# A change to a kernel

A Trainium2 kernel in raw Bass. Each change is traced through the code before it is run; then its result is given, and at the end why.

## The inputs

From the reference program:

~~~python
D_MODEL = 1024
BATCH = 1
SEQ = 512
DEPTH = 2
GRID_W = 64
CTX_LEN = 256
CONV_DIM = 512
CONV_K = 31
ML_HEADS = 4
ML_HEAD_DIM = 128
ML_DIM = ML_HEADS * ML_HEAD_DIM
ML_CHUNK = 128
MLA_HEADS = 8
QK_NOPE = 64
QK_ROPE = 32
V_HEAD = 64
Q_LORA = 768
KV_LORA = 256
ROPE_THETA = 10000.0
ROPE_FREQ = QK_ROPE // 4
MLA_SCALE = (QK_NOPE + QK_ROPE) ** -0.5
Q_BLOCK = 128
D_FF = 4 * D_MODEL
N_BRANCH = 3
LN_EPS = 1e-5
COLS = (2 * CONV_DIM, 3 * ML_DIM, ML_DIM, 4 * ML_HEADS, Q_LORA, KV_LORA, QK_ROPE, N_BRANCH * D_MODEL)
IN_SPLITS = tuple(int(s) for s in np.cumsum(COLS)[:-1])
N_IN = int(sum(COLS))
OFF_GIF = COLS[0] + COLS[1] + COLS[2]
DEPTH_2 = 1
PLE_DIM = 256
D_MIX = D_MODEL
W_GRP = D_MIX // 4
N_HEADS_GRP = 4
HEAD_DIM = W_GRP // N_HEADS_GRP
GMLP_CHUNK = 128
RGLRU_CONV = 4
RGLRU_C = 8.0
HGRN_CHUNK = 64
POOL_WINDOWS = (2, 4, 8, 16)
D_FF_2 = 2816
FFN_CONV = 3
EPS = 1e-6
COLS_A = 2 * W_GRP
COLS_B = 2 * W_GRP
COLS_C = 4 * W_GRP
COLS_D = W_GRP
OFF_B = COLS_A
def setup_inputs(seed=0):
    out = dict(first_inputs(seed))
    for name, value in second_inputs(seed + 1).items():
        if name != "x":
            out[name + "_2"] = value
    return out
def setup_inputs(seed=0):
    import zlib
    import numpy as np
    out = dict(_drawn_inputs(seed))
    spreads = {}
    factors = {'ctx': 6.951,
     'c_ctx': 6.052,
     'b_mod': 5.621,
     'b_dw': 8.0,
     'conv_norm_g': 8.0,
     'conv_norm_b': 8.0,
     'mlstm_norm_g': 8.0,
     'q_norm_g': 8.0,
     'w_uq': 8.0,
     'kv_norm_g': 8.0,
     'w_ukv': 3.712,
     'w_mla_out': 3.668,
     'b_out': 8.0,
     'b1': 8.0,
     'b2': 8.0,
     'norm1_g_2': 3.866,
     'a_ln_g_2': 128.163,
     'a_ln_b_2': 125.559,
     'b_ba_2': 154.335,
     'b_bx_2': 58.915,
     'c_norm_g_2': 86.627,
     'norm2_g_2': 13.272,
     'ffn_conv_b_2': 13.236,
     'norm3_g_2': 200.0,
     'final_g_2': 24.188,
     'a_bs_2': 17.13,
     'b_conv_b_2': 20.849,
     'd_scale_2': 13.355,
     'p_2': 8.0,
     'w_pe_2': 8.0,
     'w_pg_2': 8.0}
    for name, (base, spread) in spreads.items():
        noise = np.random.default_rng([zlib.crc32(name.encode()), seed]).standard_normal(out[name].shape)
        drawn = base * np.exp(spread * noise) if base else spread * noise
        out[name] = jnp.asarray(drawn.astype(out[name].dtype))
    for name, factor in factors.items():
        out[name] = (out[name] * factor).astype(out[name].dtype)
    return out
~~~

## The kernel

This version passes the check below. Parts that the changes do not touch are left out, as marked.

~~~python
from contextlib import ExitStack
import numpy as np
import concourse.bass as bass
from concourse import mybir
F32 = mybir.dt.float32
F32R = mybir.dt.float32r
I32 = mybir.dt.int32
ALU = mybir.AluOpType
ACT = mybir.ActivationFunctionType
AX = mybir.AxisListType
P = 128
D = 1024
KT = D // P
TX, TC = 512, 256
T = TX + TC
NTX, NT = TX // P, T // P
DEPTH = 2
ALPHA = (2 * DEPTH) ** 0.25
# ... lines 19 to 22 left out
MLA_HEADS, NOPE, ROPE, VH = 8, 64, 32, 64
PAIRS = MLA_HEADS // 2
# ... lines 25 to 34 left out
GROUP = P
SLOT = KT * GROUP
# ... lines 37 to 40 left out
LEAD = 2
# ... lines 42 to 45 left out
        self.sem, self.before = sem, 0
    def at(self, k):
        return self.before + k
# ... lines 49 to 51 left out
    def __init__(self, name, first, groups, loads, body, split, split_first, looped, kts=None):
        self.kts = kts or [KT] * body
        self.name, self.first, self.groups, self.loads, self.body = name, first, groups, loads, body
# ... lines 55 to 78 left out
        axis, half, k = d // (2 * f), d // f % 2, d % f
# ... lines 80 to 132 left out
        for name, src, at in tile:
# ... lines 134 to 139 left out
    first = a["w_mod"][0][:, 0:2 * D].reshape(KT, P, 2, KT, P).transpose(3, 1, 0, 2, 4)
# ... lines 141 to 152 left out
def plan_weights(core, a):
    runs, core.runs = [], {}
    def add(name, groups, loads, body=4, split=True, looped=True, kts=None):
        before = runs[-1] if runs else None
# ... lines 157 to 161 left out
        core.runs[name] = run
# ... lines 163 to 220 left out
    core.run_list = runs
    core.n_groups = runs[-1].first + runs[-1].groups
# ... lines 223 to 251 left out
    core.loaded = max(core.loaded, min(upto, core.n_groups))
# ... lines 253 to 266 left out
    at = order.index(q) - LEAD
    if isinstance(i, int) and i == 0 and at < 0:
        split = [r.first + g for r in core.run_list for g in range(r.groups) if r.split[g % r.body]]
        at = split.index(run.first + q) - LEAD
# ... lines 271 to 303 left out
def bodies(eng, n, before=0):
# ... lines 305 to 312 left out
    at = order.index(q) + LEAD
# ... lines 314 to 325 left out
def gemm(core, f, width=T):
    return bank(core, 2 * f, width)
def product(core, pe, run, i, q, use, f, high, low, kts=KT, width=T, first=True, last=True, m=P, ready=None, cuts=None, between=None, late=0, ks=None, done=True):
# ... lines 329 to 340 left out
        for a, b, at in cuts:
# ... lines 342 to 345 left out
        for a, b, at in cuts:
# ... lines 347 to 355 left out
        mm = with_low(k)
    for k in later:
        with_high(k)
        mm = with_low(k)
    if done:
        mm.then_inc((core.weights_used if done is True else done).sem, 1)
def paired_products(core, pe, run, q, use, f, high, low, ready, width=T, cuts=None, between=None):
# ... lines 363 to 368 left out
        for a, b, at in cuts:
# ... lines 370 to 373 left out
        for a, b, at in cuts:
# ... lines 375 to 384 left out
        mm = with_low(0, k)
# ... lines 386 to 391 left out
        if between is not None and k in between:
# ... lines 393 to 395 left out
        mm = with_low(1, k)
# ... lines 397 to 431 left out
        mm = part(0, 0, k, low, last=(k == KT - 1))
# ... lines 433 to 436 left out
        mm = part(1, 1, k, high, last=(k == behind - 1))
# ... lines 438 to 447 left out
def view(core, at, n, width=T):
    return core.arena[:, at:at + n * width].rearrange("p (f t) -> p f t", t=width)
A_QT, A_KT, A_VA, A_SIGO = 0, 3072, 6144, 9240
A_CONV = 12312
ARENA = 16452
R_CQ, R_CKV, R_GIF, RANKS = 0, 6 * T, 8 * T, 9 * T
# ... lines 454 to 468 left out
def col(core, name, k=0, n=1):
    return core.vec[:, core.cols[name] + k:core.cols[name] + k + n]
class FirstModulation:
    def __init__(self, core, a, near):
        self.core, self.source = core, a["first_modulation"]
# ... lines 474 to 476 left out
        self.sums = bank(core, 7, 4 * KT)
# ... lines 478 to 496 left out
    def turn_rows(self, pe, m):
        pe.wait_ge(self.copied.sem, self.copied.at(m + 1))
        pe.wait_ge(self.ready.sem, self.ready.at(m + 1))
        pe.matmul(self.sums[:, 4 * m:4 * m + 4], self.rows[:, m], self.pick, start=True, stop=True).then_inc(self.turned.sem, 1)
# ... lines 501 to 520 left out
    core.tokens_in = [core.flag(f"tokens_loaded{k}") for k in range(KT)]
    core.constants_in, core.vectors_in, cond_in = (core.flag(n + "_loaded") for n in ("constants", "vectors", "conditions"))
    core.cleared, cond_ready = core.flag("rows_cleared"), core.flag("conditions_ready")
    first = core.first = FirstModulation(core, a, near)
# ... lines 525 to 579 left out
        mm = pe.matmul(sums[:, 4 * pair:4 * pair + 4], rows(pair), core.cond_pick, start=True, stop=True)
# ... lines 581 to 587 left out
    for at in (8, 32):
# ... lines 589 to 595 left out
        self.core, self.high, self.low = core, high, low
# ... lines 597 to 629 left out
class Modulated(Features):
# ... lines 631 to 636 left out
    def make_high(self, act, tiles=range(KT), free=None):
        for k in tiles:
            if free is not None:
                free(k)
            for j, a, b in self.spans:
                ins = act.activation(self.high[:, k, a:b], self.core.x[:, k, a:b], ACT.Identity, scale=self.scale(k, j),
                                     bias=self.shift(k, j))
            ins.then_inc(self.high_made.sem, 1)
            if k in self.act_tiles:
                self.wait(act, k - 2)
                for j, a, b in self.spans:
                    ins = act.activation(self.tmp[:, k % 2, a:b], self.core.x[:, k, a:b], ACT.Identity, scale=self.scale(k, j),
                                         bias=self.shift(k, j))
                ins.then_inc(self.made_by_act.sem, 1)
    def make_low(self, dve, tiles=range(KT), free=None):
        for k in range(tiles[0], tiles[-1] + 2):
            if k in tiles and k not in self.act_tiles:
                if k >= 2:
                    self.wait(dve, k - 2)
                for j, a, b in self.spans:
                    ins = dve.tensor_scalar(self.tmp[:, k % 2, a:b], self.core.x[:, k, a:b], self.scale(k, j),
                                            self.shift(k, j), ALU.mult, ALU.add)
                ins.then_inc(self.made.sem, 1)
            if k > tiles[0]:
                self.low_part(dve, k - 1, free)
    def make_low_in_turn(self, dve, k):
        if k >= 2:
            self.wait(dve, k - 2)
        for j, a, b in self.spans:
            ins = dve.tensor_scalar(self.tmp[:, k % 2, a:b], self.core.x[:, k, a:b], self.scale(k, j), self.shift(k, j), ALU.mult,
                                    ALU.add)
        ins.then_inc(self.made.sem, 1)
# ... lines 669 to 694 left out
        mm = pe.matmul(out[:, a:b], core.ones[rows, :], partial[rows, a:b], start=True, stop=True)
# ... lines 696 to 702 left out
        self.rd, self.both = [slice(0, 4), slice(32, 36)], slice(0, 36)
GATES = T + 272
def project_stage(core, l, seam=None):
    nc, both = core.nc, l == 0
# ... lines 707 to 733 left out
        core.u.modulate(l, 0, 1, T, tmp, act_tiles=())
# ... lines 735 to 745 left out
    def _(sp):
        sp.wait_ge(used.sem, core.runs[f"conv{l}"].first + (2 if seam is None else 0))
# ... lines 748 to 822 left out
    def _(act):
# ... lines 824 to 854 left out
        for n, (name, g) in enumerate(order):
# ... lines 856 to 900 left out
            elif (name, g) == ("o", 3):
# ... lines 902 to 905 left out
                for j, (_, _, w, _, _) in enumerate(norms):
                    act.wait_ge(logged.sem, logged.at(j + 1))
                    act.activation(rstd[:, j, 0:w], rstd[:, j, 0:w], ACT.Exp, scale=-0.5).then_inc(rstd_step.sem, 1)
            if n == order.index(("o", 3)) + gates_after:
# ... lines 910 to 912 left out
                act.activation(logsig, logsig, ACT.Exp, scale=-1.0).then_inc(gate_step.sem, 1)
                act.wait_ge(gate_step.sem, gate_step.at(2))
                act.activation(logsig, logsig, ACT.Ln, bias=1.0).then_inc(gate_step.sem, 1)
            if (name, g) == ("qkv", 6):
                for step, k in enumerate((F_, B_, W_)):
                    act.wait_ge(args_ready.sem, args_ready.at(2 * step + 2))
                    act.activation(rows[gates.both, k, :], rows[gates.both, k, :], ACT.Exp).then_inc(row_exp.sem, 1)
                act.wait_ge(args_ready.sem, args_ready.at(8))
                act.activation(gates.mrow[gates.both, 6:12], gates.mrow[gates.both, 6:12], ACT.Exp).then_inc(row_exp.sem, 1)
# ... lines 922 to 929 left out
    def _(dve):
# ... lines 931 to 970 left out
        def gate_rows():
            maximum, mrow, rd, both_rows = gates.maximum, gates.mrow, gates.rd, gates.both
            step = [0]
            def row(ins):
                step[0] += 1
                ins.then_inc(row_step.sem, 1)
# ... lines 977 to 1009 left out
            args = lambda ins: ins.then_inc(args_ready.sem, 2)
# ... lines 1011 to 1070 left out
class SquareSum:
    def __init__(self, core, dve, tmp):
        self.nc, self.dve, self.tmp, self.total, self.step = core.nc, dve, tmp, core.square_sum, core.flag("square_step")
        self.nc.vector.memset(self.total, 0.0).then_inc(self.step.sem, 1)
    def add(self, x, n, before=0):
        self.dve.wait_ge(self.step.sem, self.step.at(2 * n + 1) + 2 * before)
        self.nc.vector.tensor_tensor(self.tmp, x, x, ALU.mult).then_inc(self.step.sem, 1)
        self.dve.wait_ge(self.step.sem, self.step.at(2 * n + 2) + 2 * before)
        self.nc.vector.tensor_tensor(self.total, self.total, self.tmp, ALU.add).then_inc(self.step.sem, 1)
class TokenScale:
    def __init__(self, core, rstd, half, squares, count=D, name="token"):
        self.core, self.rstd, self.half, self.squares, self.count = core, rstd, half, squares, count
        self.summed, self.logged, self.step = (core.flag(f"{name}_{n}") for n in ("summed", "logged", "step"))
    def sum(self, pe):
        total = self.core.flag("square_step")
        pe.wait_ge(total.sem, total.at(0))
        pe.matmul(self.squares, self.core.ones, self.core.square_sum, start=True, stop=True).then_inc(self.summed.sem, 1)
    def first_guess(self, act):
# ... lines 1089 to 1091 left out
        act.activation(self.rstd, self.rstd, ACT.Exp, scale=-0.5).then_inc(self.step.sem, 1)
# ... lines 1093 to 1106 left out
class Turning:
    def __init__(self, core, l):
        self.core, self.kt, self.va, self.gates = core, view(core, A_KT, 4), va_view(core), Gates(core)
# ... lines 1110 to 1120 left out
        copied, at = (self.s["k_copied"], i) if i < self.early else (self.s["v_copied"], 4)
# ... lines 1122 to 1133 left out
    def values(self, pe, h):
# ... lines 1135 to 1144 left out
        both = self.gates.both
# ... lines 1146 to 1152 left out
        both = self.gates.both
        self.core.nc.vector.tensor_copy(self.core.round_ones[both, :], self.core.ones[both, :]).then_inc(self.s["picks_ready"].sem, 1)
    def keep_totals(self, out, recip, recip_ctx):
        p = PAIRS - 1
# ... lines 1157 to 1162 left out
    def divide(self, pool, ctx):
        pool.wait_ge(self.s["inverted"].sem, self.s["inverted"].at(self.parts if ctx else 4))
        result, by = self.quotients[ctx]
        self.core.nc.gpsimd.tensor_tensor(result, result, by, ALU.mult).then_inc(self.s["divided"].sem, 1)
# ... lines 1167 to 1169 left out
def attention_stage(core, l):
    nc, both = core.nc, l == 0
# ... lines 1172 to 1174 left out
    kr_and_one, one_row = core.ranks[NOPE:QH + 1, R_GIF:R_GIF + T], core.ranks[QH:QH + 1, R_GIF:R_GIF + T]
    keys_of = [core.free[:, h * T:(h + 1) * T] for h in range(MLA_HEADS)]
    queries = [core.free[:, at:at + PAIRS * T].rearrange("p (f t) -> p f t", t=T) for at in (F_MLA, 8 * T)]
# ... lines 1178 to 1184 stand in the diff
    first, second = core.parts
    in_first_pair = [[first[:, j, :] for j in range(2)], [second[:, 0, :], core.query_part]]
    round_keys, round_queries = ([in_first_pair[kind] if p == 2 else in_ring[kind] for p in range(PAIRS)] for kind in range(2))
    in_parts = [p > 0 for p in range(PAIRS)]
    low_keys = [[first[:, 2 * p + j, :] for j in range(2)] for p in range(PAIRS)]
    low_queries = [[second[:, (PAIRS, 0)[j] + p, :] for j in range(2)] for p in range(PAIRS)]
# ... lines 1191 to 1194 left out
    recip_ctx = core.rope[:, 2 * TC:3 * TC]
    small_max = core.conv[:, SPARE + TX + P:SPARE + TX + P + 40]
    row_gap, last_totals = 32, bank(core, 6, TC)
# ... lines 1198 to 1200 left out
    s = {n: core.flag("at_" + n) for n in (
        "projected", "kr_step", "kr_rotated", "one_ready", "kr_copied", "raw_copied", "rope_step", "q_rotated", "even_copied", "odd_copied",
        "v_copied", "v_copied_by_act", "rounded", "rough_scored", "max_ready", "rows_turned", "rows_copied", "odd_rows_copied", "scored", "exp_ready",
        "added", "attended", "totaled", "result_copied", "totals_copied", "inverted", "divided", "query_low", "key_low")}
    roughs, scores, result, totals = [gemm(core, n) for n in range(2)], [bank(core, 6 + j, TX) for j in range(2)], bank(core, 4, TX), bank(core, 5, TX)
    ctx_results, rows = [bank(core, 4 if p + 1 < PAIRS else 0, TC) for p in range(PAIRS)], [bank(core, 3, TX), bank(core, 2, TX)]
# ... lines 1207 to 1215 left out
    last_use = {"qr0": ("rope", 0), "qr1": ("rope", 1), f"v{NT - 1}": ("kv", 1)} | {f"qn{p}": ("nope", p) for p in range(PAIRS)}
# ... lines 1217 to 1228 left out
    items = NT + 1 if both else NT
    steps_of = [(p, i) for p in range(PAIRS) for i in range(items)]
    units = [(j, r) for j in range(2) for r in range(NTX)] + ([(j, NTX) for j in range(2)] if both else [])
    units_of = {1: (0, 1), 2: (2, None), 3: (3, 4), 4: (5, None), 5: (6, 7), 6: (8, 9)} if both else {i: (2 * i - 2, 2 * i - 1) for i in range(1, 5)}
    row_sets, closings = (2, 2) if both else (1, 1)
    adds_of_pair = 2 * (items - 1)
    def unit_at(p, i, j):
        return units_of.get(i, (None, None))[j] if p + 1 < PAIRS else None
    def rough_at(p, u):
        return roughs[u % 2 if p else 0]
    def adds_until(p, i, j):
        return p * adds_of_pair + 2 * (max(i, 1) - 1) + j + 1
# ... lines 1241 to 1246 stand in the diff
    max_row = lambda p, j, a, b: (round_queries[p][j] if in_parts[p] else queries[j][:, p, :])[QH:QH + 1, a:b]
    inverse_at = {0: [(0, 0)], 2: [(0, 1)], 4: [(1, 0)]} if both else {1: [(0, 0)], 3: [(0, 1)]}
# ... lines 1249 to 1252 left out
    last_of = lambda p, ctx: p * items + (NT if ctx else NT - 1)
# ... lines 1254 to 1259 left out
    def _(pe):
# ... lines 1261 to 1307 left out
        def unit(p, u):
            j, r = units[u]
            n = p * len(units) + u
            if r in (0, NTX):
                pe.wait_ge(s["rounded"].sem, s["rounded"].at(4 * p + (2 * j + 2 if p else j + 3)))
            if n:
                pe.wait_ge(s["max_ready"].sem, s["max_ready"].at(n - 1 if p and u else n))
            if both and p and u == 1:
                for copied in (s["rows_copied"], s["odd_rows_copied"]):
                    pe.wait_ge(copied.sem, copied.at(row_sets * p))
            rough = rough_at(p, u)
            if r < NTX:
                for a, b in parts(T):
                    mm = pe.matmul(rough[:, a:b], round_queries[p][j][0:QH, r * P:(r + 1) * P], round_keys[p][j][0:QH, a:b],
                                   start=True, stop=True, skip_group_check=True)
            else:
                for c in range(NT - NTX):
                    mm = pe.matmul(rough[:, c * TC:(c + 1) * TC], round_queries[p][j][0:QH, TX + c * P:TX + (c + 1) * P],
                                   round_keys[p][j][0:QH, TX:T], start=True, stop=True, skip_group_check=True)
            mm.then_inc(s["rough_scored"].sem, 1)
        def turn_rows(p, ctx):
            pe.wait_ge(s["max_ready"].sem, s["max_ready"].at((p + 1) * len(units) if ctx else p * len(units) + 2 * NTX))
            for r in range(NTX, NT) if ctx else range(NTX):
                at = (r - NTX if ctx else r) * P
                mm = pe.matmul(rows[ctx][ctx * 64:ctx * 64 + row_gap + 1, at:at + P], small_max[:, r:r + row_gap + 1], core.ident,
                               start=True, stop=True, skip_group_check=True)
            mm.then_inc(s["rows_turned"].sem, 1)
# ... lines 1335 to 1380 left out
        def score(g, j):
            p, i = steps_of[g]
            if g:
                pe.wait_ge(s["exp_ready"].sem, s["exp_ready"].at(2 * g - 1 + j))
# ... lines 1385 to 1395 left out
            if i < NT:
                mm = scored_tile(scores[j], p, j, slice(i * P, (i + 1) * P), slice(0, TX))
            else:
                pe.wait_ge(copied.sem, copied.at(row_sets * p + 2))
                for x in range(NT - NTX):
                    mm = scored_tile(scores[j][:, x * TC:(x + 1) * TC], p, j, slice(TX + x * P, TX + (x + 1) * P), slice(TX, T))
            mm.then_inc(s["scored"].sem, 1)
        def total(p, ctx):
            n = p * closings + ctx
            pe.wait_ge(s["added"].sem, s["added"].at(adds_until(p, NT if ctx else NT - 1, 1)))
            last_ctx = ctx and p + 1 == PAIRS
# ... lines 1407 to 1410 left out
            for j in range(2):
                source, to = (ctx_sums[j], last_totals if last_ctx else totals[:, 0:TC]) if ctx else (sums[j], totals)
                mm = pe.matmul(to[j * VH:(j + 1) * VH, :], core.ones[:, 0:VH], source, start=True, stop=True, skip_group_check=True)
            mm.then_inc(s["totaled"].sem, 1)
        def attend(g):
            p, i = steps_of[g]
            n = p * closings
            pe.wait_ge(s["exp_ready"].sem, s["exp_ready"].at(2 * g + 2))
            if g == 0:
                pe.wait_ge(s["v_copied"].sem, s["v_copied"].at(3))
                pe.wait_ge(s["v_copied_by_act"].sem, s["v_copied_by_act"].at(3))
            if i < NT:
# ... lines 1423 to 1429 stand in the diff
                    pe.wait_ge(s["result_copied"].sem, s["result_copied"].at(n + 1))
                else:
                    pe.wait_ge(turning.s["k_copied"].sem, turning.s["k_copied"].at(turning.early))
# ... lines 1433 to 1439 stand in the diff
            first, second = unit_at(p, i, 0), unit_at(p, i, 1)
# ... lines 1441 to 1456 stand in the diff
            elif both and i == 0 and p:
                total(p - 1, 1)
            if g in mod_steps:
                b = mod_steps.index(g)
                if b:
                    if p + 1 < PAIRS:
# ... lines 1463 to 1469 left out
            if i == 0 and both:
                turn_rows(p, 1)
            if p + 1 == PAIRS and i in turn_at:
                if i == turn_at[0]:
                    for copied in (s["rows_copied"], s["odd_rows_copied"]):
                        pe.wait_ge(copied.sem, copied.at(row_sets * PAIRS))
                turning.keys(pe, i - 1)
# ... lines 1477 to 1483 stand in the diff
    @block.scalar
    def _(act):
        def raw_queries(r):
            projected(act, f"qr{r}")
            act.activation(raw[r][:, 0:wq], spot(f"qr{r}")[:, 0:wq], ACT.Copy, scale=MLA_SCALE).then_inc(s["raw_copied"].sem, 1)
# ... lines 1489 to 1499 stand in the diff
            act.activation(round_queries[p][j][0:QH, 0:wq], queries[j][0:QH, p, 0:wq], ACT.Copy).then_inc(s["rounded"].sem, 1)
        def rounded_keys(p, j):
# ... lines 1502 to 1508 left out
        def row_copy(p, ctx):
            act.wait_ge(s["rows_turned"].sem, s["rows_turned"].at(row_sets * p + ctx + 1))
            n, lo = (TC, TX) if ctx else (TX, 0)
            act.activation(max_row(p, 0, lo, lo + n), rows[ctx][ctx * 64:ctx * 64 + 1, 0:n], ACT.Copy).then_inc(s["rows_copied"].sem, 1)
        def close_attended(p):
            act.wait_ge(s["attended"].sem, s["attended"].at(last_of(p, 0) + 1))
            act.activation(out[:, p, 0:TX], result, ACT.Copy).then_inc(s["result_copied"].sem, 1)
# ... lines 1516 to 1528 left out
        for p in range(PAIRS):
            if p == 1:
                spread_copy(2)
            elif p == 2:
# ... lines 1533 to 1536 left out
                act.activation(mean[:, 0:wz], mean[:, 0:wz], ACT.Exp, scale=-0.5).then_inc(c["step"].sem, 1)
# ... lines 1538 to 1561 left out
        for t in range(1, NT, 2):
# ... lines 1563 to 1565 left out
            act.activation(values[:, t].rearrange("p h e -> p (h e)"), v_bank(t), ACT.Copy).then_inc(s["v_copied_by_act"].sem, 1)
# ... lines 1567 to 1582 left out
        p, kept = PAIRS - 1, turning.s["tail_copied"]
        act.wait_ge(s["attended"].sem, s["attended"].at(last_of(p, 0) + 1))
        act.activation(out[:, p, 0:TX], result, ACT.Copy).then_inc(kept.sem, 1)
# ... lines 1586 to 1588 left out
        if both:
            act.wait_ge(s["attended"].sem, s["attended"].at(last_of(p, 1) + 1))
# ... lines 1591 to 1594 left out
    def _(pool):
# ... lines 1596 to 1602 left out
            if h == 4:
                pool.wait_ge(s["q_rotated"].sem, s["q_rotated"].at(2))
            nc.gpsimd.tensor_copy(keys_of[h][NOPE:QH + 1, :], kr_and_one).then_inc(s["kr_copied"].sem, 1)
# ... lines 1606 to 1622 stand in the diff
            pool.wait_ge(s["inverted"].sem, s["inverted"].at(inverses * p + 2 + ctx))
            nc.gpsimd.tensor_tensor(out[:, p, a:b], out[:, p, a:b], source, ALU.mult).then_inc(s["divided"].sem, 1)
        for g, (p, i) in enumerate(steps_of):
# ... lines 1626 to 1631 left out
    def _(dve):
        def rotate_queries(r):
# ... lines 1634 to 1638 left out
            for i in range(4):
# ... lines 1640 to 1643 left out
                ins = nc.vector.tensor_tensor(dst[:, 0:TX], raw[r][rows, 0:TX], mixed[r][rows, 0:TX], ALU.add)
            ins.then_inc(s["q_rotated"].sem, 1)
# ... lines 1646 to 1660 left out
        def row_copy(p, ctx):
            dve.wait_ge(s["rows_turned"].sem, s["rows_turned"].at(row_sets * p + ctx + 1))
            n, lo = (TC, TX) if ctx else (TX, 0)
            nc.vector.tensor_copy(max_row(p, 1, lo, lo + n), rows[ctx][ctx * 64 + 32:ctx * 64 + 33, 0:n]).then_inc(s["odd_rows_copied"].sem, 1)
# ... lines 1665 to 1672 left out
        def close_attended(p):
            width, lo, source = (TC, TX, ctx_results[p]) if both else (TX, 0, result)
            dve.wait_ge(s["attended"].sem, s["attended"].at(last_of(p, closings - 1) + 1))
# ... lines 1676 to 1720 left out
        for p in range(PAIRS):
# ... lines 1722 to 1727 left out
        for t in range(0, NT, 2):
            projected(dve, f"v{t}")
            nc.vector.tensor_copy(values[:, t].rearrange("p h e -> p (h e)"), v_bank(t)).then_inc(s["v_copied"].sem, 1)
            for u in range(t + 5, min(t + 7, len(units))):
# ... lines 1732 to 1742 stand in the diff
                maximum(p + 1, second)
            if i == 0 and p:
                close_attended(p - 1)
# ... lines 1746 to 1749 left out
            if i == 0 and both:
                row_copy(p, 1)
            for ctx, which in (inverse_at if p + 1 < PAIRS else inverse_at_last).get(i, []) if p else []:
                invert(p - 1, ctx, which)
            for kind, j in lows_at.get(i, []) if p + 1 < PAIRS and in_parts[p + 1] else []:
                (query_low if kind == "query" else key_low)(p + 1, j)
            if p + 1 == PAIRS:
# ... lines 1757 to 1760 left out
        dve.wait_ge(s["scored"].sem, s["scored"].at(2 * len(steps_of)))
# ... lines 1762 to 1784 left out
def mlstm_stage(core, l, hidden):
    nc, both = core.nc, l == 0
# ... lines 1787 to 1795 left out
    at = R_CQ
# ... lines 1797 to 1807 left out
    at = R_GIF - 2 * 532
# ... lines 1809 to 1872 left out
    def _(pe):
# ... lines 1874 to 1899 left out
        for n, (d, c, out) in enumerate(steps):
# ... lines 1901 to 1918 left out
            if out:
# ... lines 1920 to 1925 left out
                mm.then_inc(s["attended"].sem, 1)
    @block.scalar
    def _(act):
        def decays(n):
# ... lines 1930 to 1932 left out
            if k >= 2:
                act.wait_ge(s["attended"].sem, s["attended"].at(k - 1))
# ... lines 1935 to 1954 left out
    def _(pool):
# ... lines 1956 to 1970 left out
        def divide(n):
# ... lines 1972 to 1974 left out
            values, recip = num[k % 2][:, :, 0:P], den[k % 2][:, 8:12].unsqueeze(2).to_broadcast([P, 4, P])
            if fresh[n]:
                nc.gpsimd.tensor_tensor(hs[:, c], values, recip, ALU.mult).then_inc(added.sem, 1)
            else:
                nc.gpsimd.tensor_tensor(values, values, recip, ALU.mult).then_inc(added.sem, 1)
                pool.wait_ge(added.sem, added.at(pool_steps[n] - 1))
                nc.gpsimd.tensor_tensor(hs[:, c], hs[:, c], values, ALU.add).then_inc(added.sem, 1)
# ... lines 1982 to 1996 left out
    def _(dve):
        def probs(n):
# ... lines 1999 to 2010 left out
        def numerator(n):
            k = out_no[n]
            dve.wait_ge(s["attended"].sem, s["attended"].at(k + 1))
# ... lines 2014 to 2045 left out
    core.head_norm = HeadNorm(core, l, s, hs, mean_var, shift, sigo, mla, mla_out, ntk, len(outs), n_steps, pool_steps[outs[-1]],
                              heads_of_act, lambda dve: moments(dve, stat_late), lambda dve: denominator(dve, n_steps - 1), divide_late)
class LateModulation:
    def __init__(self, core, l, a, heads_out):
        self.core, self.l, self.n = core, l, 2 if l == 0 else 1
# ... lines 2051 to 2092 left out
        first, last = self.until[b, i, f]
# ... lines 2094 to 2114 left out
class HeadNorm:
    def __init__(self, core, l, s, hs, mean_var, shift, sigo, mla, mla_out, ntk, n_outs, n_steps, n_added, of_act, late_moments,
                 last_denominator, divide_late):
        self.core, self.l, self.s, self.hs, self.mean_var, self.shift, self.sigo = core, l, s, hs, mean_var, shift, sigo
# ... lines 2119 to 2130 left out
    def free_high(self, act, k):
        s = self.s
        if k == 4:
            act.wait_ge(s["attended"].sem, s["attended"].at(self.n_outs))
# ... lines 2135 to 2206 left out
    nc, both = core.nc, l == 0
# ... lines 2208 to 2362 left out
def scale_residual(core, act, l, g, bias, spans, after=None):
    ready = core.flag("gated_bias_ready")
    act.wait_ge(ready.sem, ready.at(1))
    for k in range(KT):
        if after is not None:
            after(k)
        for j, (a, b) in enumerate(spans):
            ins = act.activation(core.x[:, k, a:b], core.x[:, k, a:b], ACT.Identity, scale=ALPHA, bias=core.gated_bias[:, k, j:j + 1])
            if j == len(spans) - 1:
                ins.then_inc(core.flag("residual_scaled").sem, 1)
# ... lines 2373 to 2376 left out
def add_total(core, dve, k, w, x_ready, before=0):
# ... lines 2378 to 2380 left out
    if k:
        dve.wait_ge(step.sem, step.at(before + k))
        core.nc.vector.tensor_tensor(core.total[:, 0:w], core.total[:, 0:w], x, ALU.add).then_inc(step.sem, 1)
    else:
        core.nc.vector.tensor_copy(core.total[:, 0:w], x).then_inc(step.sem, 1)
class Seam:
    def __init__(self, core, l, following, ranges, tiles, cols, gains, spans, first_gain, first_bias):
        self.core, self.nc, self.l, self.following, self.ranges = core, core.nc, l, following, ranges
        self.y, self.square_total, self.total = tiles[0:2], tiles[2], tiles[3]
# ... lines 2390 to 2411 left out
        at = 5 * 512 + TC if j == 2 else 7 * 512 + 8 * j
# ... lines 2413 to 2475 left out
    def add_tile(self, dve, k, a, b, late):
        v, x = self.nc.vector, self.core.x
        total, squares, y = self.total[:, a:b], self.square_total[:, a:b], self.y[k % 2][:, a:b]
# ... lines 2479 to 2481 left out
            v.tensor_tensor(total, total if k > 1 else x[:, 0, a:b], x[:, k, a:b], ALU.add).then_inc(self.s["total"].sem, 1)
# ... lines 2483 to 2502 left out
        at = 1 + 8 * h
# ... lines 2504 to 2611 left out
    def finish(self, act, k):
        for h, (a, b) in enumerate(self.ranges):
# ... lines 2614 to 2616 left out
            ins = act.activation(x, x, ACT.Identity, scale=col(self.core, f"ln2_g{self.l}", k), bias=col(self.core, f"ln2_b{self.l}", k))
# ... lines 2618 to 2628 left out
        self.core, self.nc = core, core.nc
# ... lines 2630 to 2644 left out
        act.activation(self.e, self.z, ACT.Exp, scale=-1.0).then_inc(self.exped.sem, 1)
# ... lines 2646 to 2666 left out
class TokenSquares:
    def __init__(self, core, seam, rstd, cols):
        self.core, self.nc, self.seam, self.rstd = core, core.nc, seam, rstd
        self.mean, self.half, self.first, self.exact = (cols[:, 4 * n:4 * n + 4] for n in range(4))
        self.sums, self.wide = seam.col_sum(2, 0, NTX), bank(core, 7, TX)
# ... lines 2672 to 2682 left out
    def add(self, dve):
        total = self.seam.square_total
# ... lines 2685 to 2697 left out
        act.activation(self.first, self.mean, ACT.Sqrt, bias=self.core.eps[:, 1:2]).then_inc(self.s["root"].sem, 1)
# ... lines 2699 to 2726 left out
def out_mlp_stage(core, l, seam):
    nc, both = core.nc, l == 0
# ... lines 2729 to 2742 left out
    total, square_total, shift, mean, rstd, half = core.total, *(tile(n) for n in range(9, 14))
# ... lines 2744 to 2748 left out
    if both:
        cuts = [(0, 512, 0), (512, T + 4, 512)]
        pieces = [(a, b, lambda t, a=a, b=b: t[:, a:b]) for a, b in spans]
        result = [lambda f, a=a, b=b: gemm(core, f)[:, a:b] for a, b in spans]
    else:
# ... lines 2754 to 2756 left out
        result = [lambda f: bank(core, 2 * f, 1024).rearrange("p (g e) -> p g e", e=512)[:, :, 0:256]]
    extra = lambda f: bank(core, 2 * f, 1024)[:, T:T + 2 * ns]
    if not both:
        core.gate_rates = GateRates(core)
# ... lines 2761 to 2773 left out
    def _(pe):
# ... lines 2775 to 2783 left out
        def sums():
# ... lines 2785 to 2831 left out
    def _(act):
# ... lines 2833 to 2840 left out
        for k in range(KT):
# ... lines 2842 to 2849 left out
            for j, (a, b) in enumerate(spans):
                ins = act.activation(u.high[:, k, a:b], core.x[:, k, a:b], ACT.Copy, scale=gain[:, k, j:j + 1])
# ... lines 2852 to 2872 left out
        def residual(q):
            act.wait_ge(s["normalised"].sem, s["normalised"].at(q + 1))
            for j, (a, b) in enumerate(spans):
                ins = act.activation(core.x[:, q, a:b], core.x[:, q, a:b], ACT.Identity, scale=res_gain[:, q:q + 1],
                                     bias=res_bias[:, q, j:j + 1])
            ins.then_inc(scaled.sem, 1)
        for i, last in bodies(act, quarters, 1):
            for q in range(KT):
# ... lines 2881 to 2884 left out
                for j, (a, b, _) in enumerate(pieces):
                    ins = act.activation(tmp[:, a:b], pre_of[own(i, q)][:, a:b], ACT.Relu,
# ... lines 2887 to 2910 left out
    def _(dve):
# ... lines 2912 to 2939 left out
        def add_branch(q, gates, ready, n=ns):
            ready()
            for j, (a, b) in enumerate(spans[0:n]):
                x = core.x[:, q, a:b]
                ins = nc.vector.scalar_tensor_tensor(x, gemm(core, q % 2)[:, a:b], mod[:, gates + q, j:j + 1], x, ALU.mult, ALU.add)
            ins.then_inc(free[q % 2].sem, 1)
        for k in range(KT):
# ... lines 2947 to 2954 left out
            for j, (a, b) in enumerate(spans):
                ins = nc.vector.scalar_tensor_tensor(u.low[:, k, a:b], core.x[:, k, a:b], gain[:, k, j:j + 1],
# ... lines 2957 to 2984 left out
        def evict(i, q):
# ... lines 2986 to 2992 left out
            for j, (a, b, piece) in enumerate(pieces):
                ins = nc.vector.scalar_tensor_tensor(piece(to), piece(mean), cols[:, j:j + 1], result[j](q % 2), ALU.mult, ALU.add)
# ... lines 2995 to 3077 left out
    core.mix = s_view(core, S_MIX, 8)
    levels = core.arena[:, S_CONST:S_CONST + 8 * P].bitcast(I32)
    core.levels = levels.rearrange("p (l t) -> p l t", t=P)
    core.pool_inv = s_view(core, S_CONST + 8 * P, 2)
    at = [S_SCRATCH]
# ... lines 3083 to 3086 left out
    core.xb = take(2 * (TX + XB_PAD)).rearrange("p (f t) -> p f t", f=2)
    core.xd = take(2 * (TX + POOL_PAD)).rearrange("p (f t) -> p f t", f=2)
    core.diag = take(6 * P).rearrange("p (m e) -> p m e", e=P)
    core.ws = take(4 * P).rearrange("p (h s) -> p h s", s=P)
    core.bs = take(4 * P)[0:1, :]
    core.take = take
def mixer_stage(core, a, seam):
# ... lines 3094 to 3122 left out
    sums = [take(2 * width).rearrange("p (f t) -> p f t", t=width) for _ in range(2)]
# ... lines 3124 to 3158 left out
    at = {}
# ... lines 3160 to 3359 left out
    def _(sp):
# ... lines 3361 to 3367 left out
        sp.dma_start(core.arena[:, S_CONST:S_CONST + N_SECOND], a["second"]).then_inc(loaded.sem, 16)
# ... lines 3369 to 3525 left out
    def _(act):
        def exps(lev):
            act.wait_ge(args.sem, args.at(lev + 1))
            for half in range(2):
                x = level(facs[lev % 2], lev, half)
                act.activation(x, x, ACT.Exp, scale=-1.0 if half == 0 else 1.0).then_inc(expd.sem, 1)
# ... lines 3532 to 3542 left out
        for i in range(run.groups):
# ... lines 3544 to 3557 left out
            if i == 4:
                act.wait_ge(step.sem, step.at(at["to chunk end"]))
                act.activation(dl, chunked(bb)[:, :, CHUNK - 1].rearrange("p (f n) -> p f n", f=2), ACT.Exp).then_inc(exped.sem, 1)
                act.activation(flat(facs[1]), flat(facs[1]), ACT.Exp).then_inc(exped.sem, 1)
                exps(0)
            if i == 5:
                act.wait_ge(step.sem, step.at(at["short conv 1"]))
                act.activation(flat(qe), flat(bb), ACT.Exp).then_inc(exped.sem, 1)
# ... lines 3566 to 3568 left out
            if i == 6:
# ... lines 3570 to 3577 left out
                for f in range(2):
                    act.activation(r[:, f], r[:, f], ACT.Exp, scale=neg[:, f:f + 1]).then_inc(rates.sem, 1)
# ... lines 3580 to 3834 left out
def ple_stage(core, a, out):
# ... lines 3836 to 3860 left out
    def _(sp):
# ... lines 3862 to 3866 left out
        sp.wait_ge(stored.sem, stored.at(16 * NTX))
# ... lines 3868 to 3980 left out
    core.square_sum = core.space(core.all, "square_sum", TX)
    core.p_input = a["p_columns"].rearrange("(f p) t -> p f t", p=P)
# ... lines 3983 to 3993 left out
        core.u = core.u3
# ... lines 3995 to 4004 left out
def build(nc, a, out, cols):
    core = Core()
    core.nc = nc
    with ExitStack() as ctx:
        def sb(name, shape):
            return ctx.enter_context(nc.sbuf_tensor(name, shape, F32))
# ... lines 4011 to 4018 left out
        core.flag, core.retire = signal, retire
        core.weights_landed = [ctx.enter_context(nc.semaphore(f"weights_landed{s}")) for s in range(SLOTS)]
        core.weights_used, core.high_ready, core.split_ready = signal("weights_used"), signal("high_parts_ready"), signal("weights_split")
        core.tile_free = [signal(f"product_tile{f}_free") for f in range(4)]
        core.ps = ctx.enter_context(nc.psum_tensor("ps", [P, 8 * 512], F32))[:, :]
# ... lines 4024 to 4029 stand in the diff
            return stack.enter_context(nc.sbuf_tensor(name, [P, n], F32, side=side))[:, :]
        def features(stack, name, n, width, kind=Features, side="left"):
# ... lines 4032 to 4054 left out
        with ExitStack() as layers:
# ... lines 4056 to 4062 left out
            near = nc.alloc_sbuf_tensor_at("first_modulation", [P, 4, KT, 2, P], F32,
                                           offset=nc.sbuf_base + (4 * (ARENA - A_CONV) + 31) // 32 * 32)[:, :, :, :, :]
            setup_stage(core, a, near)
            seam = None
            for l in range(DEPTH):
                w, late = (T, TX) if l == 0 else (TX, TX)
                with ExitStack() as branches:
                    core.conv = space(branches, f"conv{l}", ARENA - A_CONV)
                    with ExitStack() as outer:
                        core.ranks = space(outer, f"ranks{l}", RANKS)
                        core.query_part = nc.alloc_sbuf_tensor_at(f"query_part{l}", [P, T], F32R,
                                                                  offset=nc.sbuf_base - 4 * RANKS + 4 * (NT * 512 + 6 * TX))[:, :]
# ... lines 4075 to 4119 left out
def kernel(**inputs):
# ... lines 4121 to 4126 left out
    base, rope, second = constants()
# ... lines 4128 to 4136 left out
~~~

## The check

Each version is built for the chip and then run in the instruction-level simulator with its race detector on. The run must end, and the outputs must be finite and agree with the reference within bounds. A version can fail by a data race, a semaphore race, a deadlock, NaN or inf, wrong values, a read of memory that it has not written, or a refusal by the build. The simulator fills memory that was never written with NaN and refuses most reads of bytes that still belong to an earlier tile.

## Change 1, to the kernel above

~~~diff
--- before.py
+++ after.py
@@ -1178,7 +1178,11 @@
     out = queries[0]
     values = core.ranks[:, 0:NT * MLA_HEADS * VH].rearrange("p (n h e) -> p n h e", n=NT, e=VH)
     at = NT * MLA_HEADS * VH
-    probs = [core.ranks[:, at + n * TX:at + (n + 1) * TX] for n in range(4)]
+    halved = lambda ap: ap.rearrange("p (x t) -> p x t", t=TC)
+    probs = [halved(core.ranks[:, at + n * TX:at + (n + 1) * TX]) for n in range(4)]
+    probs += [tile[:, :, T:SLOT] for tile in core.ring_ends]
+    probs_of = lambda g, j: probs[(2 * g + j) % len(probs)]
+    deep = len(probs) // 2
     sums = [core.ranks[:, at + (4 + j) * TX:at + (5 + j) * TX] for j in range(2)]
     ctx_sums = [core.rope[:, j * TC:(j + 1) * TC] for j in range(2)]
     in_ring = [[tile[:, j, 0:T] for j in range(2)] for tile in (core.ring_high, core.ring_low)]
@@ -1241,6 +1245,8 @@
     mod_steps = [g for g, (p, i) in enumerate(steps_of) if both and i in (2, 4)]
     n_steps = len(mod_steps)
     assert 2 * n_steps == n_mods
+    values_behind = lambda g: [] if g == 0 else {0: [g - 1] if both else [g - 2, g - 1], 2: [g - 2, g - 1], 4: [g - 2, g - 1],
+                                                 6: [g - 2, g - 1]}.get(steps_of[g][1], [])
     halves = [(0, TC), (TC, TX)]
     lows_at = {1: [("query", 0)], 3: [("key", 0)], 4: [("query", 1)], 5: [("key", 1)]} if both else \
         {2: [("query", 0), ("key", 0)], 4: [("query", 1), ("key", 1)]}
@@ -1423,7 +1429,7 @@
                 if i == 0 and p:
                     pe.wait_ge(s["result_copied"].sem, s["result_copied"].at(n))
                 for j in range(2):
-                    mm = pe.matmul(result[j * VH:(j + 1) * VH, :], values[:, i, 2 * p + j, :], probs[(2 * g + j) % 4],
+                    mm = pe.matmul(result[j * VH:(j + 1) * VH, :], values[:, i, 2 * p + j, :], probs_of(g, j),
                                    start=(i == 0), stop=(i == NT - 1), skip_group_check=True)
             else:
                 if p + 1 < PAIRS:
@@ -1433,7 +1439,7 @@
                 for x in range(NT - NTX):
                     for j in range(2):
                         mm = pe.matmul(ctx_results[p][j * VH:(j + 1) * VH, :], values[:, NTX + x, 2 * p + j, :],
-                                       probs[(2 * g + j) % 4][:, x * TC:(x + 1) * TC], start=(x == 0), stop=(x == NT - NTX - 1),
+                                       probs_of(g, j)[:, x, :], start=(x == 0), stop=(x == NT - NTX - 1),
                                        skip_group_check=True)
             mm.then_inc(s["attended"].sem, 1)
         for g, (p, i) in enumerate(steps_of):
@@ -1441,16 +1447,20 @@
             score(g, 0)
             if p and i == 1 and not both:
                 total(p - 1, 0)
-            if i == items - 1 and p + 1 < PAIRS:
+            if i == items - 1 and p + 1 < PAIRS and not both:
                 turn_rows(p + 1, 0)
             if first is not None:
                 if g == 1:
                     pe.wait_ge(s["v_copied_by_act"].sem, s["v_copied_by_act"].at(3))
                 unit(p + 1, first)
+            for of in values_behind(g):
+                attend(of)
+            if i == items - 1 and p + 1 < PAIRS and both:
+                turn_rows(p + 1, 0)
+            if i % 2 == 0 and second is not None:
+                unit(p + 1, second)
             score(g, 1)
-            if g:
-                attend(g - 1)
-            if second is not None:
+            if i % 2 and second is not None:
                 unit(p + 1, second)
             if both and i == NT:
                 total(p, 0)
@@ -1477,7 +1487,8 @@
                 turning.values(pe, i - 1)
         for n in range(turning.early, NT):
             turning.keys(pe, n)
-        attend(len(steps_of) - 1)
+        for of in [len(steps_of) - 1] if both else range(len(steps_of) - 2, len(steps_of)):
+            attend(of)
         total(PAIRS - 1, closings - 1)
         if both:
             turn_mods(n_steps - 1).then_inc(mod_turned.sem, 1)
@@ -1489,11 +1500,11 @@
         def exponent(g, j):
             p, i = steps_of[g]
             act.wait_ge(s["scored"].sem, s["scored"].at(2 * g + j + 1))
-            if g >= 2:
-                act.wait_ge(s["attended"].sem, s["attended"].at(g - 1))
-                before, at = steps_of[g - 2]
+            if g >= deep:
+                act.wait_ge(s["attended"].sem, s["attended"].at(g - deep + 1))
+                before, at = steps_of[g - deep]
                 act.wait_ge(s["added"].sem, s["added"].at(adds_until(before, at, j)))
-            act.activation(probs[(2 * g + j) % 4], scores[j], ACT.Exp).then_inc(s["exp_ready"].sem, 1)
+            act.activation(probs_of(g, j), halved(scores[j]), ACT.Exp).then_inc(s["exp_ready"].sem, 1)
         def rounded_queries(p, j):
             if p == 2 and in_parts[p]:
                 act.wait_ge(s["kr_copied"].sem, s["kr_copied"].at(MLA_HEADS))
@@ -1606,17 +1617,17 @@
         pool.wait_ge(s["kr_copied"].sem, s["kr_copied"].at(MLA_HEADS))
         def add(g, j):
             p, i = steps_of[g]
-            here = probs[(2 * g + j) % 4]
+            here, total = probs_of(g, j), halved(sums[j])
             pool.wait_ge(s["exp_ready"].sem, s["exp_ready"].at(2 * g + j + 1))
             if i == NT:
-                ins = nc.gpsimd.tensor_tensor(ctx_sums[j], here[:, 0:TC], here[:, TC:2 * TC], ALU.add)
+                ins = nc.gpsimd.tensor_tensor(ctx_sums[j], here[:, 0, :], here[:, 1, :], ALU.add)
             elif i == 1:
                 if p and j == 0:
                     pool.wait_ge(s["totaled"].sem, s["totaled"].at(closings * p))
-                ins = nc.gpsimd.tensor_tensor(sums[j], probs[(2 * g - 2 + j) % 4], here, ALU.add)
+                ins = nc.gpsimd.tensor_tensor(total, probs_of(g - 1, j), here, ALU.add)
             else:
                 pool.wait_ge(s["added"].sem, s["added"].at(adds_until(p, i - 1, j)))
-                ins = nc.gpsimd.tensor_tensor(sums[j], sums[j], here, ALU.add)
+                ins = nc.gpsimd.tensor_tensor(total, total, here, ALU.add)
             ins.then_inc(s["added"].sem, 1)
         def divide(p, ctx):
             source, a, b = ((recip, 0, TX), (recip_ctx, TX, T))[ctx]
@@ -1732,11 +1743,13 @@
                 maximum(0, u)
         row_copy(0, 0)
         for g, (p, i) in enumerate(steps_of):
-            if i == items - 1 and p + 1 < PAIRS:
+            first, second = unit_at(p, i, 0), unit_at(p, i, 1)
+            if i == items - 1 and p + 1 < PAIRS and not both:
                 row_copy(p + 1, 0)
-            first, second = unit_at(p, i, 0), unit_at(p, i, 1)
             if first is not None:
                 maximum(p + 1, first)
+            if i == items - 1 and p + 1 < PAIRS and both:
+                row_copy(p + 1, 0)
             if i == 1 and p and not both:
                 close_totals(p - 1)
             if second is not None:
@@ -4024,6 +4037,8 @@
         core.ring = sb("weight_ring", [P, SLOTS, SLOT])
         core.ring_high, core.ring_low = (ctx.enter_context(nc.sbuf_tensor(f"weights_{part}", [P, LEAD, SLOT], F32R))
                                          for part in ("high", "low"))
+        core.ring_ends = [nc.alloc_sbuf_tensor_at(f"ring_ends{n}", [P, LEAD, SLOT], F32, offset=nc.sbuf_base - 4 * (2 - n) * LEAD * SLOT)[:, :, :]
+                          for n in range(2)]
         x = sb("x_features", [P, KT * T])
         core.x = x[:, :].rearrange("p (f t) -> p f t", t=T)
         def space(stack, name, n, side="left"):
~~~

### Trace

1. Hunks in order.
 - `probs` grows from 4 to 6 tiles shaped [P, 2, 256]; `probs_of` and `deep` are added.
 - `values_behind` sets which `attend` calls each step makes.
 - Two `attend` operands (PE) now index through `probs_of`.
 - The PE step loop batches `attend`, moves `unit(p + 1, second)` before `score(g, 1)` on even i, and when `both` moves `turn_rows(p + 1, 0)` behind `unit(p + 1, first)`. This touches `small_max`, rows bank 3, `rough_scored` and `max_ready`.
 - The tail calls `attend` once or twice.
 - `exponent` (ACT) waits `deep` steps back on `attended` and `added`.
 - Pool `add` uses the new views.
 - DVE moves `row_copy(p + 1, 0)` behind `maximum(p + 1, first)` when `both`.
 - `core.ring_ends` aliases the two split-weight rings.

2. Shapes and addresses. SLOT = 8·128 = 1024, T = 768, LEAD = 2. `tile[:, :, T:SLOT]` is [P, 2, 256], the same shape as `halved` of 512 columns. Each ring part is 2·1024·4 = 8192 bytes per partition. The offsets `nc.sbuf_base - 4 * (2 - n) * LEAD * SLOT` are base−16384 and base−8192. They coincide with high and low if `sbuf_base` is the cursor just after those two allocations, which is how `near` and `query_part` use it. The keys and queries in `in_ring` occupy 0:T of each slot and do not meet T:SLOT. No extra space is taken.

3. Operands. Pool reads and writes SBUF only, ACT reads a PSUM bank as [P, 2, 256] and writes F32, and PE reads an F32 moving operand of 512 columns. The context step takes `[:, x, :]`, 256 columns, matching the 256 output columns. All have legal memories, and dim 0 is still the partition dimension.

4. Does the six-deep ring have a reader left behind on reuse? g=0 takes tiles 0,1; g=1 takes 2,3; g=2 takes 4,5; g=3 takes 0,1 again. `exponent(3, j)` waits attended ≥ 1, which is `attend(0)`, and added at `adds_until(0, 0, j)` = j+1, the i=1 add that reads `probs_of(g - 1, j)`. At g=9, the tile came from g=6 (i=6): attended ≥ 7 and added ≥ 11+j, the context adds. Reuse within the stage closes.

5. Can the batching deadlock? With `both`, items = 7. Attends run: g=2: 0,1; g=4: 2,3; g=6: 4,5; g=7: 6; g=9: 7,8. `score(5, 0)` needs `exp(4, 0)`, which needs attended ≥ 2; g=2 supplied it. `score(9, 0)` needs `exp(8)`, needing attended ≥ 6; g=6 supplied 6. At the end g=27 attends 25 and 26, and the tail attends 27. Without `both`, items = 6, even steps take the two previous ones and the tail takes 22,23; `exp(23)` needs attended ≥ 21, and g=22 has supplied 22. Each step is attended once, in order. No cycle appears here.

6. Order of PE and DVE at i=6 with `both`. PE: `score(g, 0)`, `unit(p+1, 8)`, attends, `turn_rows(p+1, 0)`, `unit(p+1, 9)`, `score(g, 1)`. DVE: `maximum(8)`, `row_copy(p+1, 0)`, `maximum(9)`. Unit 9 waits for max_ready 10(p+1)+8, already met by units 0 to 7, so no cycle arises. Its output is bank 2 columns 0:512, while the turned rows are in bank 3; no bank conflict arises from that pair.

7. What does the moved `turn_rows` read, and who writes it meanwhile? The stationary operand is `small_max[:, r:r + row_gap + 1]` with `row_gap` = 32 and r = 0..3. It reads columns 0:33, 1:34, 2:35 and 3:36. Columns 4 and 5 are in every one of them, though only the first and last column of each slice become wanted rows. The context call uses r = 4, 5, so its j=0 maxima live in columns 4 and 5, and its j=1 maxima in 36 and 37. Unit 8 is `(0, NTX)`, whose two 128-query tiles give exactly columns 4 and 5.

8. What orders that write against the read? `turn_rows(p+1, 0)` waits `max_ready` at `p * len(units) + 2 * NTX`, for p+1=1: 18, meaning units 0..7 of that pair. Unit 8's maximum is count 19. Before the change, `turn_rows` stood ahead of `unit(p + 1, first)` on PE, so `rough_scored` of unit 8 came after the turn and the DVE could not begin `maximum(8)` while the turn read. Now unit 8 signals `rough_scored` first, so `maximum(8)` on the DVE may write columns 4 and 5 while PE loads columns 0..35.

9. Do the attends in between close it? `attend(4)` and `attend(5)` at g=6 wait `exp_ready` ≥ 12, an ACT count for scores made at g=5 or earlier; the waits inside `exponent` are `scored`, `attended` and `added`. None carries `maximum(8)`. The DVE's later `row_copy` waits for `rows_turned`, but that is after `maximum(8)` on its own queue. The reverse order is not established either. The body of `maximum` is left out; where its results lie follows from the slices of `turn_rows`. The Trainium skill's overview says engines run in parallel and synchronise only through semaphores, so this pair is unordered in memory. The polluted product rows are 1..31, which are not copied, so values need not change; the overlap itself remains.

10. The ring ends after the stage. In layer 1 the last step g=23 has 23 % 3 = 2, so tiles 4,5, and it is attended only in the tail. The printed DVE wait after the loop is `s["scored"].at(2 * len(steps_of))`, 48, which precedes `exp(23, 1)`. If the hidden lines then split weights into the rings, that is a second overlap. Those lines are left out, so this stays open.

11. Other moves. Non-`both` keeps `turn_rows` and `row_copy` ahead of the units, and has none at i=5, so layer 1 lacks the step 8 pair. First writes of tiles 4,5 at g=2 follow scores that PE issued after the projections; matmuls complete in program order by the skill's TensorE page, so the projections' ring reads are over.

12. Forecast. The first fault met is in layer 0, at pair 0, i=6: `small_max` columns 4 and 5 written by the DVE's unit-8 maximum while PE's `turn_rows(1, 0)` reads them, with no wait in either direction. The possible ring overlap comes later and is of the same class. A data race is expected.

Verdict before the run: it fails with a data race (chance of passing: 13 in 100).

### Result

The version failed with a data race.

~~~text
RaceCondition: Single-core race (core 0)
WRITE(conv0) without proper synchronization with prior op READ(conv0) which is PE instruction #2007, but this WRITE is only synchronized with PE instructions through #2002.
Prior Instruction I-3372 :  PE Matmult wait:S[at_max_ready_84]>=18 out=[dt.float32@ps_set+1536:[[4096, 33], [1, 128]]] in=[dt.float32@constants_set:[[900, 128], [1, 128]], dt.float32@conv0_set+3952:[[4140, 128], [1, 33]]] start_tensor_calc=True stop_tensor_calc=True tile_size=(128, 64) tile_position=(0, 0) 
Current Instruction I-4636 : DVE TensorReduce wait:S[at_rough_scored_83]>=19 out=[dt.float32@conv0_set+3956:[[4140, 128], [1, 2]]] in=[dt.float32@ps_set:[[4096, 128], [256, 2], [1, 256]]] op=AluOpType.max axis=AxisListType.X negate=True  update:S[at_max_ready_84]++1
  Fi
~~~

## Trying a fix

Step 8 found it: I-3372, waiting `max_ready` 18, reads 33 columns from 3952; I-4636, released by `rough_scored` 19, writes two at 3956. The moved `turn_rows` must wait for count 19. Step 10's likely ring overlap, including Pool's last reads, is mended alongside.

~~~diff
--- before.py
+++ after.py
@@ -1182,4 +1182,6 @@
     probs = [halved(core.ranks[:, at + n * TX:at + (n + 1) * TX]) for n in range(4)]
     probs += [tile[:, :, T:SLOT] for tile in core.ring_ends]
+    if not both:
+        probs = probs[4:] + probs[:4]
     probs_of = lambda g, j: probs[(2 * g + j) % len(probs)]
     deep = len(probs) // 2
@@ -1246,4 +1248,5 @@
     n_steps = len(mod_steps)
     assert 2 * n_steps == n_mods
+    ring_adds = adds_until(PAIRS - 1, items - 2 if both else items - 3, 1)
     values_behind = lambda g: [] if g == 0 else {0: [g - 1] if both else [g - 2, g - 1], 2: [g - 2, g - 1], 4: [g - 2, g - 1],
                                                  6: [g - 2, g - 1]}.get(steps_of[g][1], [])
@@ -1333,5 +1336,6 @@
             mm.then_inc(s["rough_scored"].sem, 1)
         def turn_rows(p, ctx):
-            pe.wait_ge(s["max_ready"].sem, s["max_ready"].at((p + 1) * len(units) if ctx else p * len(units) + 2 * NTX))
+            pe.wait_ge(s["max_ready"].sem, s["max_ready"].at((p + 1) * len(units) if ctx else
+                                                              p * len(units) + 2 * NTX + (1 if both and p else 0)))
             for r in range(NTX, NT) if ctx else range(NTX):
                 at = (r - NTX if ctx else r) * P
@@ -1501,4 +1505,6 @@
             p, i = steps_of[g]
             act.wait_ge(s["scored"].sem, s["scored"].at(2 * g + j + 1))
+            if g == len(steps_of) - 1:
+                act.wait_ge(s["added"].sem, s["added"].at(ring_adds))
             if g >= deep:
                 act.wait_ge(s["attended"].sem, s["attended"].at(g - deep + 1))
@@ -1773,4 +1779,5 @@
                     turning.round_triangles()
         dve.wait_ge(s["scored"].sem, s["scored"].at(2 * len(steps_of)))
+        dve.wait_ge(s["added"].sem, s["added"].at(ring_adds))
         for n in range(turning.early, NT):
             turning.copy_keys(dve, n)
~~~

Unit 8 precedes the turn on PE and its maximum needs no later PE work, so count 19 is reachable and orders write before read. Unit 9 stays behind the turn. In layer 1 the last ring use becomes g=21, attended at g=22; the added waits cover Pool's reads. Left-out waits and other reuse of the delayed tiles remain the main risk, so success is likely but not certain. Chance of passing: 72 in 100.

The patched version passed the check.

The run confirms count 19 as enough order for the turn; the patched version was not run on a chip. That wait cures the fault and gives up the turn's overlap with unit 8's maximum. With `turn_rows(p + 1, 0)` behind the attends and unit 8 behind the turn, the old count 18 would also do. The tile rotation and the `ring_adds` waits rest on guesses at left-out lines; nothing shows that they are needed, so they may over-order.

## Why change 1 failed

The deciding rule, in the Trainium skill's overview, is that engines run in parallel and order only through semaphores. In the starting kernel PE turned the rows before unit 8, so the `rough_scored` increment that releases `maximum(8)` came after the read and covered it. By the code a chip's results would probably survive: columns 4 and 5 reach only product rows 1 to 5, while the copies take rows 0 and 32. Not run on a chip.

The trace in hindsight. The forecast was right, and steps 7 and 8 decided it. Step 9 is false in one number: "The polluted product rows are 1..31". Columns 4 and 5 land in rows 4 and 5 for r = 0 and in rows 1 and 2 for r = 3, so the rows are 1 to 5. Its conclusion about the copied rows stands.

Step 2 rested on an assumed allocation cursor, step 9 on the hidden `maximum` body, step 10 on hidden DVE lines, and step 11 on hidden projections. The message confirms the `maximum` write. Step 10's doubt stays open: the patched version rotates the layer 1 tiles and adds waits before the tail, so its pass does not show whether the ring ends collided without them.

To carry over. When a signalling producer on one engine is moved ahead of a wide read, check whether the consumer it releases writes inside that read, counting the columns whose products are discarded.
